# A change to a kernel

A Trainium2 kernel in raw Bass for eight cores. Each change is traced through the code before it is run; then its result is given, and at the end why.

## The reference

~~~python
import math
import jax, jax.numpy as jnp
from jax import lax
import numpy as np
D_MODEL = 1024
BATCH = 16
SEQ = 2048
DEPTH = 1
DEC_BATCH = 8
DEC_SEQ = 2048
PAST_LEN = 128
N_HEADS = 8
HEAD_DIM = 64
V_HEAD_DIM = 2 * HEAD_DIM
QK_WIDTH = 2 * N_HEADS * HEAD_DIM
V_WIDTH = N_HEADS * V_HEAD_DIM
N_FOURIER_GROUPS = 4
FOURIER_GROUP = 128
FOURIER_WIDTH = N_FOURIER_GROUPS * FOURIER_GROUP
IN_WIDTH = 2 * QK_WIDTH + V_WIDTH + FOURIER_WIDTH
N_BRANCHES = 2
D_FF = 4 * D_MODEL
ROPE_THETA = 10000.0
Q_BLOCK = 128
EPS = 1e-6
LAMBDA_STD = 0.1
kernel_name = "gated_diffattn_fnet_encoder"
def rmsnorm(x, g):
    xf = x.astype(jnp.float32)
    y = xf * lax.rsqrt(jnp.mean(xf * xf, axis=-1, keepdims=True) + EPS)
    return (y * g.astype(jnp.float32)).astype(x.dtype)
def rope(x):
    S, Dh = x.shape[2], x.shape[3]
    half = Dh // 2
    freqs = ROPE_THETA ** (-jnp.arange(half, dtype=jnp.float32) * 2.0 / Dh)
    ang = jnp.arange(S, dtype=jnp.float32)[:, None] * freqs[None, :]
    cos, sin = jnp.cos(ang), jnp.sin(ang)
    xf = x.astype(jnp.float32)
    x1, x2 = xf[..., :half], xf[..., half:]
    out = jnp.concatenate([x1 * cos - x2 * sin, x2 * cos + x1 * sin], axis=-1)
    return out.astype(x.dtype)
def diff_attention(q, k, v, lam):
    B, H2, S, Dh = q.shape
    nb = S // Q_BLOCK
    qb = q.reshape(B, H2, nb, Q_BLOCK, Dh).transpose(2, 0, 1, 3, 4)
    scale = Dh ** -0.5
    def block(qblk):
        s = jnp.einsum('bhqd,bhkd->bhqk', qblk, k, preferred_element_type=jnp.float32) * scale
        p = jax.nn.softmax(s, axis=-1).reshape(B, N_HEADS, 2, Q_BLOCK, S)
        a = p[:, :, 0] - lam * p[:, :, 1]
        return jnp.einsum('bhqk,bhkd->bhqd', a.astype(v.dtype), v)
    o = lax.map(block, qb)
    return o.transpose(1, 2, 0, 3, 4).reshape(B, N_HEADS, S, V_HEAD_DIM)
def encoder_layer(x, lambda_init, g_mix, w_in, g_q, g_k, lam_q1, lam_k1, lam_q2, lam_k2,
                  g_sub, w_attn_br, w_four_br, w_gate, b_gate, w_out, g_mlp, w_up, w_down):
    B, S, _ = x.shape
    h = rmsnorm(x, g_mix)
    proj = h @ w_in
    q, k, v, f = jnp.split(proj, [QK_WIDTH, 2 * QK_WIDTH, 2 * QK_WIDTH + V_WIDTH], axis=-1)
    q = rmsnorm(q.reshape(B, S, 2 * N_HEADS, HEAD_DIM), g_q).transpose(0, 2, 1, 3)
    k = rmsnorm(k.reshape(B, S, 2 * N_HEADS, HEAD_DIM), g_k).transpose(0, 2, 1, 3)
    q, k = rope(q), rope(k)
    v = v.reshape(B, S, N_HEADS, V_HEAD_DIM).transpose(0, 2, 1, 3)
    lam = (jnp.exp(jnp.sum(lam_q1.astype(jnp.float32) * lam_k1.astype(jnp.float32)))
           - jnp.exp(jnp.sum(lam_q2.astype(jnp.float32) * lam_k2.astype(jnp.float32)))
           + lambda_init)
    o = diff_attention(q, k, v, lam)
    o = rmsnorm(o, g_sub) * (1.0 - lambda_init)
    o = o.transpose(0, 2, 1, 3).reshape(B, S, V_WIDTH)
    attn_out = o @ w_attn_br
    fg = f.reshape(B, S, N_FOURIER_GROUPS, FOURIER_GROUP).astype(jnp.float32)
    fr = jnp.real(jnp.fft.fft2(fg, axes=(1, 3), norm='ortho')).astype(x.dtype)
    four_out = fr.reshape(B, S, FOURIER_WIDTH) @ w_four_br
    gates = jax.nn.sigmoid((h @ w_gate + b_gate).astype(jnp.float32)).astype(x.dtype)
    gates = gates.reshape(B, S, N_BRANCHES, D_MODEL)
    mixed = gates[:, :, 0] * attn_out + gates[:, :, 1] * four_out
    x = x + mixed @ w_out
    h2 = rmsnorm(x, g_mlp)
    u = jnp.square(jax.nn.relu(h2 @ w_up))
    return x + u @ w_down
def setup_inputs(seed: int = 0) -> dict:
    key = jax.random.key(seed)
    ks = jax.random.split(key, 20)
    f32 = jnp.float32
    def nrm(k, shape, scale):
        return jax.random.normal(k, shape, f32) * scale
    def gain(k, shape):
        return 1.0 + 0.02 * jax.random.normal(k, shape, f32)
    L = DEPTH
    return {
        "x_prompt": jax.random.normal(ks[0], (BATCH, SEQ, D_MODEL), f32),
        "x_sample": jax.random.normal(ks[1], (DEC_BATCH, DEC_SEQ, D_MODEL), f32),
        "g_mix": gain(ks[2], (L, D_MODEL)),
        "w_in": nrm(ks[3], (L, D_MODEL, IN_WIDTH), D_MODEL ** -0.5),
        "g_q": gain(ks[4], (L, HEAD_DIM)),
        "g_k": gain(ks[5], (L, HEAD_DIM)),
        "lam_q1": nrm(ks[6], (L, HEAD_DIM), LAMBDA_STD),
        "lam_k1": nrm(ks[7], (L, HEAD_DIM), LAMBDA_STD),
        "lam_q2": nrm(ks[8], (L, HEAD_DIM), LAMBDA_STD),
        "lam_k2": nrm(ks[9], (L, HEAD_DIM), LAMBDA_STD),
        "g_sub": gain(ks[10], (L, V_HEAD_DIM)),
        "w_attn_br": nrm(ks[11], (L, V_WIDTH, D_MODEL), V_WIDTH ** -0.5),
        "w_four_br": nrm(ks[12], (L, FOURIER_WIDTH, D_MODEL), FOURIER_WIDTH ** -0.5),
        "w_gate": nrm(ks[13], (L, D_MODEL, N_BRANCHES * D_MODEL), D_MODEL ** -0.5),
        "b_gate": nrm(ks[14], (L, N_BRANCHES * D_MODEL), 0.02),
        "w_out": nrm(ks[15], (L, D_MODEL, D_MODEL), D_MODEL ** -0.5),
        "g_mlp": gain(ks[16], (L, D_MODEL)),
        "w_up": nrm(ks[17], (L, D_MODEL, D_FF), D_MODEL ** -0.5),
        "w_down": nrm(ks[18], (L, D_FF, D_MODEL), D_FF ** -0.5),
    }
def reference(x_prompt, x_sample, g_mix, w_in, g_q, g_k, lam_q1, lam_k1, lam_q2, lam_k2,
              g_sub, w_attn_br, w_four_br, w_gate, b_gate, w_out, g_mlp, w_up, w_down):
    yp, ys = x_prompt, x_sample
    for l in range(DEPTH):
        lambda_init = 0.8 - 0.6 * math.exp(-0.3 * l)
        params = (g_mix[l], w_in[l], g_q[l], g_k[l], lam_q1[l], lam_k1[l], lam_q2[l], lam_k2[l],
                  g_sub[l], w_attn_br[l], w_four_br[l], w_gate[l], b_gate[l], w_out[l],
                  g_mlp[l], w_up[l], w_down[l])
        yp = encoder_layer(yp, lambda_init, *params)
        ys = encoder_layer(ys, lambda_init, *params)
    return (yp, ys)
~~~

## The kernel

This version passes the check below. Parts that the changes do not touch are left out, as marked.

~~~python
import math
from contextlib import ExitStack
import numpy as np
import ml_dtypes
import concourse.bass as bass
import concourse.mybir as mybir
from concourse.bass_utils import run_bass_kernel_spmd
F32 = mybir.dt.float32
BF16 = mybir.dt.bfloat16
AF = mybir.ActivationFunctionType
ALU = mybir.AluOpType
AX = mybir.AxisListType
N_CORES = 8
SEQ = 2048
# ... lines 15 to 17 left out
NTC = SEQ // 512
# ... lines 19 to 22 left out
class Instr:
    __slots__ = ("eng", "fn", "deps", "is_dma", "sem", "target", "signal")
    def __init__(self, eng, fn, is_dma=False):
        self.eng = eng
# ... lines 27 to 59 left out
    def op(self, eng, fn, reads=(), writes=()):
# ... lines 61 to 64 left out
    def dma(self, eng, fn, slot, reads=(), writes=()):
# ... lines 66 to 129 left out
NPAIR = 14
O_P = 0
# ... lines 132 to 137 left out
O_H2T = 45568
# ... lines 139 to 141 left out
O_UT = 58880
# ... lines 143 to 151 left out
P_QK = (43008, 45056)
P_T0, P_T1 = 43008, 50688
P_TB = 83456
P_COS, P_SIN = 54784, 75264
LAG = 2
GATE_AT = 150
NSLOT = 166
def ovc(lo, n):
    return [("ov", c) for c in range(lo // CELL, (lo + n + CELL - 1) // CELL)]
def build_program(nseq, debug=False):
# ... lines 162 to 178 left out
    dft_d = din("dft", [2, 128, 4096], BF16)
# ... lines 180 to 183 left out
    wb_g = dscr("wb_g", [4, 128, 4096], BF16)
# ... lines 185 to 192 left out
    h_d = dscr("h_s", [128, 16384], BF16)
    fr_d = dscr("fr_s", [2, 128, 4, SEQ], BF16)
    with ExitStack() as st:
# ... lines 196 to 200 left out
        vecs = sb("vecs", [128, 36], F32)
        lams = sb("lams", [128, 4, 64], F32)
        sm = sb("sm", [128, 32], F32)
        nyq = sb("nyq", [128, 16], BF16)
        ycn = sb("ycn", [128, 4], BF16)
        ov = sb("ov", [128, OVN], BF16)
        ident, blk, rotm, ones, onesm, ccm, nscm, sel1, sel2 = [cmat[:, i, :] for i in range(9)]
        gm, gmlp, bg = vecs[:, 0:8], vecs[:, 8:16], vecs[:, 16:32]
        gq, gk, gsub = vecs[:, 32:33], vecs[:, 33:34], vecs[:, 34:35]
        epsc = sm[:, 0:1]
# ... lines 211 to 216 stand in the diff
            return ov[:, lo:lo + n].bitcast(F32)
        def bank(i):
            return pall[:, i, :]
        def bres(i):
            return ("bank", i)
        def MM(out, lhsT, rhs, start, stop, reads, writes, tp=None):
            if tp is None:
                P.op("pe", lambda e: e.matmul(out, lhsT=lhsT, rhs=rhs, start=start, stop=stop), reads, writes)
            else:
                P.op("pe", lambda e: e.matmul(out, lhsT=lhsT, rhs=rhs, start=start, stop=stop, tile_position=tp), reads, writes)
        def TR(out, in_, reads, writes):
            P.op("pe", lambda e: e.transpose(out, in_, ident), reads + ["cmat"], writes)
        def ACT(out, in_, func, reads, writes, bias=None, scale=None, accum_out=None):
            kw = {}
            if bias is not None:
                kw["bias"] = bias
            if scale is not None:
                kw["scale"] = scale
            if accum_out is not None:
                kw["accum_out"] = accum_out
            P.op("act", lambda e: e.activation(out=out, in_=in_, func=func, **kw), reads, writes)
        def TT(out, in0, in1, op, reads, writes, eng="dve"):
            P.op(eng, lambda e: e.tensor_tensor(out=out, in0=in0, in1=in1, op=op), reads, writes)
        def STT(out, in0, scalar, in1, op0, op1, reads, writes, eng="dve"):
            P.op(eng, lambda e: e.scalar_tensor_tensor(out=out, in0=in0, scalar=scalar, in1=in1, op0=op0, op1=op1), reads, writes)
        def TS1(out, in0, scalar1, op0, reads, writes, eng="dve"):
            P.op(eng, lambda e: e.tensor_scalar(out=out, in0=in0, scalar1=scalar1, scalar2=None, op0=op0), reads, writes)
        def TS2(out, in0, scalar1, scalar2, op0, op1, reads, writes, eng="dve"):
            P.op(eng, lambda e: e.tensor_scalar(out=out, in0=in0, scalar1=scalar1, scalar2=scalar2, op0=op0, op1=op1), reads, writes)
        def CP(out, in_, reads, writes, eng="dve"):
# ... lines 247 to 252 left out
        def DMA(q, out, in_, slot, reads, writes):
            P.dma(q, lambda e: e.dma_start(out=out, in_=in_), slot, reads=reads, writes=writes)
# ... lines 255 to 266 left out
        def conv(dst, src, res, late=None):
            sl = ("cv", ncv[0])
            ncv[0] += 1
            fn = lambda: DMA("pool", dst, src, sl, [], [res])
            if late is None:
# ... lines 272 to 274 left out
        late_list = []
        def conv_qk(n, after):
            hp, w = n // 2, n % 2
            d = wb_qk[hp].rearrange("p (w k n) -> p w k n", w=2, k=8)
            DMA("pool", d[:, w], w_in_r[:, :, w * 1024 + hp * 256:w * 1024 + (hp + 1) * 256], ("cvq", n), after, [("wqk", hp, w)])
        for jp in range(4):
            d = wb_g[jp].rearrange("p (w k n) -> p w k n", w=2, k=8)
            for w in range(2):
                conv(d[:, w], w_gate_r[:, :, w * 1024 + jp * 256:w * 1024 + (jp + 1) * 256], ("wg", jp, w), late_list)
        for ch in range(2):
            conv(wb_at[ch].rearrange("p (k n) -> p k n", k=8), w_attn_r[:, :, ch * 512:(ch + 1) * 512], ("wat", ch), late_list)
        conv(wb_fo.rearrange("p (k n) -> p k n", k=4), w_four_r, ("wfo",), late_list)
        for ch in range(2):
            conv(wb_out[ch].rearrange("p (k n) -> p k n", k=8), w_out_r[:, :, ch * 512:(ch + 1) * 512], ("wout", ch), late_list)
        for fg in range(8):
            conv(wb_up[fg].rearrange("p (k n) -> p k n", k=8), w_up_r[:, :, fg * 512:(fg + 1) * 512], ("wup", fg), late_list)
        for ch in range(2):
            for o in range(4):
                conv(wb_down[ch * 4 + o].rearrange("p (f n) -> p f n", f=8), w_down_r[:, o * 8:(o + 1) * 8, ch * 512:(ch + 1) * 512],
                     ("wdown", ch * 4 + o), late_list)
        for c, c0 in ((0, 2048), (2, 3072), (1, 2560)):
            conv(wb_vf[c].rearrange("p (k n) -> p k n", k=8), w_in_r[:, :, c0:c0 + 512], ("wvf", c), late_list)
# ... lines 297 to 309 stand in the diff
        def rms_rstd(ss_col, rs_col, reads, tagw):
            ACT(sm[:, rs_col:rs_col + 1], sm[:, ss_col:ss_col + 1], AF.Ln, reads + ["sm_eps"], [tagw + "ln"], bias=epsc, scale=1.0 / DM)
            ACT(sm[:, rs_col:rs_col + 1], sm[:, rs_col:rs_col + 1], AF.Exp, [tagw + "ln"], [tagw], scale=-0.5)
        cur = [0]
        events = {}
        def at(slot, fn):
            assert slot >= cur[0], (slot, cur[0])
            events.setdefault(slot, []).append(fn)
# ... lines 318 to 321 left out
        def wadd(key, src, ncols, reads, q, view=None):
            windex[key] = len(wlist)
            wlist.append((src, ncols, reads, q, view))
        def wchunk_fill(s, qc):
            for ch in range(2):
                wadd((s, qc, "at", ch), wb_at[ch], 4096, [("wat", ch)], "sp")
            wadd((s, qc, "fo"), wb_fo, 4096, [("wfo",)], "sp")
            for ch in range(2):
                wadd((s, qc, "out", ch), wb_out[ch], 4096, [("wout", ch)], "sp")
            for fg in range(8):
# ... lines 332 to 350 stand in the diff
            if i < 3:
                return
            while any(r not in P.writer for r in reads):
                late_list.pop(0)()
            b = i % NRING
            lo = O_RING + b * 4096
            dst = ovb(lo, ncols)
            if view is not None:
                dst = dst.rearrange(view[0], **view[1])
            DMA(q, dst, src, ("ring", b, q), reads, [("ring", b)])
        def wpump():
            while wnext[0] < len(wlist):
                i = wnext[0]
                if i >= NRING and wrel.get(i - NRING, 1 << 30) > cur[0] - LAG:
# ... lines 365 to 369 left out
        def wuse(key):
            i = windex[key]
            while wnext[0] <= i:
                j = wnext[0]
                assert j < NRING or (j - NRING) in wrel, (key, j)
                wissue(j)
                wnext[0] += 1
            return O_RING + (i % NRING) * 4096, [("ring", i % NRING)]
        def wdone(key):
            wrel[windex[key]] = cur[0]
        fill = [None, 0.0]
        def run_fill(credit):
            while fill[0] is not None and credit > 0:
                try:
                    c = next(fill[0])
                except StopIteration:
                    fill[0] = None
                    fill[1] = 0.0
                    return 0.0
                credit -= c
                fill[1] -= c
            return credit
        bcnt = [0]
        def nb():
            b = bcnt[0] % 8
            bcnt[0] += 1
            return b
        fcnt = [0]
        def fb():
# ... lines 399 to 405 stand in the diff
            for j in range(8):
                if j % 4 == 0:
                    wlo, wr = wuse((s, qc, "at", j // 4))
                bA = fb()
                for hh in range(8):
                    MM(bank(bA), ovb(wlo + hh * 512 + (j % 4) * 128, 128), ovb(oto + hh * 512, 512), hh == 0, hh == 7,
                       ovc(oto + hh * 512, 512) + wr, [bres(bA)])
                    if hh == 3:
                        yield 4
                o_s0 = O_UT + j * 2048
                TT(ovf(o_s0, 1024), bank(bA), ovf(o_s0, 1024), ALU.mult, [bres(bA)] + ovc(o_s0, 1024), ovc(o_s0, 1024))
                if j % 4 == 3:
                    wdone((s, qc, "at", j // 4))
                yield 4
            DMA("pool", ovf(O_X1, 8192).rearrange("p (t d) -> p t d", t=4), x_d[r0:r0 + 512, :].rearrange("(t p) d -> p t d", p=128),
                "x1", [], ovc(O_X1, 8192))
            wlo, wr = wuse((s, qc, "fo"))
            for j in range(8):
                bB = fb()
                for g in range(4):
                    MM(bank(bB), ovb(wlo + g * 1024 + j * 128, 128), ovb(O_FRC + g * 512, 512), g == 0, g == 3,
                       ovc(O_FRC + g * 512, 512) + wr, [bres(bB)])
                o_s0, o_s1 = O_UT + j * 2048, O_UT + j * 2048 + 1024
                TT(ovf(o_s1, 1024), bank(bB), ovf(o_s1, 1024), ALU.mult, [bres(bB)] + ovc(o_s1, 1024), ovc(o_s1, 1024))
                TT(ovb(O_MIX + j * 512, 512), ovf(o_s0, 1024), ovf(o_s1, 1024), ALU.add, ovc(o_s0, 2048), ovc(O_MIX + j * 512, 512))
                yield 4
            wdone((s, qc, "fo"))
# ... lines 433 to 452 left out
            for tt in range(4):
                for ch in range(2):
                    wlo, wr = wo[ch]
# ... lines 456 to 462 left out
                    TT(ovf(xo, 1024), bank(b), ovf(xo, 1024), ALU.add, [bres(b)] + ovc(xo, 1024), ovc(xo, 1024))
                    if tt == 3:
                        wdone((s, qc, "out", ch))
                    yield 4
                d_norm(tt)
                if tt >= 1:
                    d_tr(tt - 1)
                    yield 2
            yield 16
            d_tr(3)
            yield 6
            for fg in range(8):
                wlo, wr = wuse((s, qc, "up", fg))
                for f4 in range(4):
                    f = fg * 4 + f4
                    b = fb()
                    for k in range(8):
                        MM(bank(b), ovb(wlo + k * 512 + f4 * 128, 128),
                           ovb(O_H2T, 4096).rearrange("p (t k c) -> p t k c", t=4, k=8)[:, :, k, :], k == 0, k == 7,
                           ovc(O_H2T, 4096) + wr, [bres(b)])
                        if k == 3:
                            yield 4
                    rl = O_RL + (f % 4) * 512
                    if f % 2 == 0:
                        ACT(ovb(rl, 512), bank(b), AF.Relu, [bres(b)], ovc(rl, 512))
                    else:
                        TS1(ovb(rl, 512), bank(b), 0.0, ALU.max, [bres(b)], ovc(rl, 512))
                    TT(ovb(O_UT + f * 512, 512), ovb(rl, 512), ovb(rl, 512), ALU.mult, ovc(rl, 512), ovc(O_UT + f * 512, 512))
# ... lines 491 to 496 stand in the diff
                    for o in range(4):
                        wlo, wr = wuse((s, qc, "down", ch * 4 + o))
                        for f8 in range(8):
                            f = o * 8 + f8
                            MM(bank(b), ovb(O_UT + f * 512 + tt * 128, 128), ovb(wlo + f8 * 512, 512), f == 0, f == 31,
                               ovc(O_UT + f * 512, 512) + wr, [bres(b)])
                            if f8 == 3:
                                yield 4
                        if tt == 3:
                            wdone((s, qc, "down", ch * 4 + o))
                        if o < 3:
                            yield 4
                    xo = O_X1 + tt * 2048 + ch * 1024
                    TT(ovf(xo, 1024), bank(b), ovf(xo, 1024), ALU.add, [bres(b)] + ovc(xo, 1024), ovc(xo, 1024))
                    yield 4
# ... lines 512 to 517 stand in the diff
            DMA("sp", ovb(O_KD[i], 2048), k_d[h], ("kd", i), [("ks", h)], ovc(O_KD[i], 2048))
        def load_v(h):
# ... lines 520 to 532 stand in the diff
            it = slot_item(i)
            if it is None:
                return
            kind, h, kt = it
            sl, bi = i % 2, h % 2
            if kind == "u":
                for m in range(2):
                    rows = slice(64 * m, 64 * m + 64)
                    MM(bank(2 * sl + m), ov[rows, O_KD[bi] + kt * 128:O_KD[bi] + (kt + 1) * 128], ov[rows, O_QD[bi]:O_QD[bi] + 512], True, True,
                       ovc(O_KD[bi] + kt * 128, 128) + ovc(O_QD[bi], 512), [bres(2 * sl + m)])
            elif kind == "c":
                for part in range(2):
                    for m, sel in ((0, sel1), (1, sel2)):
                        rows = slice(64 * m, 64 * m + 64)
                        MM(bank(2 * sl + m), sel[rows, :], ov[rows, O_LH + part * 512:O_LH + part * 512 + 512], part == 0, part == 1,
                           ovc(O_LH + part * 512, 512) + ["cmat"], [bres(2 * sl + m)])
            else:
                ms_mm(2 * sl)
        def ms_mm(b):
            MM(bank(b), onesm, ovb(O_SQ, 512), True, False, ovc(O_SQ, 512) + ["cmat"], [bres(b)])
            MM(bank(b), onesm, ovb(O_E, 512), False, True, ovc(O_E, 512) + ["cmat"], [bres(b)])
# ... lines 554 to 561 stand in the diff
                return
            kind, h, kt = it
            sl = i % 2
            if kind == "u":
                lo = plo(gp0 + 8 * h + kt // 2)
                u = kt % 2
                ACT(ovb(lo, 2048).rearrange("p (m u c) -> p m u c", m=2, u=2)[:, :, u, :], pall[:, 2 * sl:2 * sl + 2, :], AF.Exp,
                    [bres(2 * sl), bres(2 * sl + 1)], ovc(lo + u * 512, 512) + ovc(lo + 1024 + u * 512, 512), scale=0.125)
            elif kind == "c":
                ACT(ovf(O_L1, 2048).rearrange("p (m c) -> p m c", m=2), pall[:, 2 * sl:2 * sl + 2, :], AF.Ln,
                    [bres(2 * sl), bres(2 * sl + 1)], ovc(O_L1, 2048))
                TT(ovf(O_L2, 1024), ovf(O_L1, 1024), ovf(O_L2, 1024), ALU.subtract, ovc(O_L1, 2048), ovc(O_L2, 1024))
            else:
                ms_act(2 * sl)
        def sums(gp, j):
            lo = plo(gp)
            for g in range(4):
                MM(pall[32 * g:32 * g + 32, B_S, :], ones[:, 0:32], ovb(lo + g * 512, 512), j == 0, j == 7,
                   ovc(lo + g * 512, 512) + ["cmat"], [bres(B_S)], tp=(0, 32 * g))
        def cstep(step):
            if step == 0:
                CP(ovb(O_LH, 512), bank(B_S), [bres(B_S)], ovc(O_LH, 512))
                TT(ovb(O_LH + 512, 512), bank(B_S), ovb(O_LH, 512), ALU.subtract, [bres(B_S)] + ovc(O_LH, 512), ovc(O_LH + 512, 512))
            else:
                ACT(ovf(O_L2, 1024), ovf(O_L2, 1024), AF.Exp, ovc(O_L2, 1024), ovc(O_L2, 1024))
                TS1(ovb(O_C, 1024).rearrange("p (u c) -> p u c", u=2), ovf(O_L2, 1024).unsqueeze(1).to_broadcast([128, 2, 512]), neglam, ALU.mult,
                    ovc(O_L2, 1024) + ["neglam"], ovc(O_C, 1024))
                ACT(ovb(O_E, 512), ovf(O_L1, 1024), AF.Exp, ovc(O_L1, 1024) + ["sm_lneps"], ovc(O_E, 512), bias=lneps, scale=2.0)
        def comb(gp):
# ... lines 591 to 593 left out
        def pv(h, gp, j):
            lo = plo(gp)
            for u in range(2):
                kt = 2 * j + u
                MM(bank(B_O), ovb(O_V[h % 2] + kt * 128, 128), ovb(lo + u * 512, 512), kt == 0, kt == 15,
                   ovc(O_V[h % 2], 2048) + ovc(lo + u * 512, 512), [bres(B_O)])
        def fin(h, qc, step):
            if step == 0:
                CP(ovf(O_OB, 1024), bank(B_O), [bres(B_O)], ovc(O_OB, 1024))
            elif step == 1:
                TT(ovb(O_SQ, 512), ovf(O_OB, 1024), ovf(O_OB, 1024), ALU.mult, ovc(O_OB, 1024), ovc(O_SQ, 512), eng="pool")
            else:
                lo = O_OT[qc % 2] + h * 512
                STT(ovb(lo, 512), ovf(O_OB, 1024), gsub8, ovf(O_RS, 1024), ALU.mult, ALU.mult,
                    ovc(O_OB, 1024) + ovc(O_RS, 1024) + ["gsub8"], ovc(lo, 512))
        gbanks = (6, 7, 0, 1, 2, 3)
        def gate_tile(s, qc, g):
            j, gi = g // 2, g % 2
            wlo, wr = wuse((s, qc, "g", j // 2))
            b = gbanks[g % 6]
            for k in range(8):
                MM(bank(b), ovb(wlo + gi * 2048 + k * 256 + (j % 2) * 128, 128),
                   ovb(O_H2T, 4096).rearrange("p (t k c) -> p t k c", t=4, k=8)[:, :, k, :], k == 0, k == 7,
                   ovc(O_H2T, 4096) + wr, [bres(b)])
            lo = O_UT + g * 1024
            ACT(ovf(lo, 1024), bank(b), AF.Sigmoid, [bres(b), "vecs"], ovc(lo, 1024), bias=bg[:, 8 * gi + j:8 * gi + j + 1], scale=1.0)
            if g % 4 == 3:
                wdone((s, qc, "g", j // 2))
        def run_events():
# ... lines 623 to 676 stand in the diff
                    it = slot_item(i - 3) if i >= 3 else None
                    if it is not None and it[0] == "u":
                        sums(gp0 + 8 * it[1] + it[2] // 2, it[2] // 2)
                wpump()
                cur[0] += 1
        def x_at(s, t):
            return 49664 + t * 2048 if s > 0 and t < 2 else P_X[t % 3]
        def hb_at(s, t):
            return (53760, 43520)[t] if s > 0 and t < 2 else P_HB[t % 2]
        def x_load(s, t):
            lo = x_at(s, t)
            DMA("sp", ovf(lo, 2048), x_d[s * SEQ + t * 128:s * SEQ + (t + 1) * 128, :], ("xa", lo), [], ovc(lo, 2048))
        def a0_norm(s, t):
            i = t % 2
            lo, hl = x_at(s, t), hb_at(s, t)
            xa, c_xa = ovf(lo, 2048), ovc(lo, 2048)
            hb, c_hb = ovb(hl, 1024), ovc(hl, 1024)
            ACT(hb, xa, AF.Square, c_xa, c_hb + [("ssx", i)], accum_out=sm[:, 10 + i:11 + i])
            rms_rstd(10 + i, 12 + i, [("ssx", i)], "rsx%d" % i)
            TS1(hb, xa, sm[:, 12 + i:13 + i], ALU.mult, c_xa + ["rsx%d" % i], c_hb)
        def prep(s):
            def rope_load():
                DMA("sp", ovf(P_COS, 4096), rope_d[:, 0, :], "cos", [], ovc(P_COS, 4096))
                DMA("sp", ovf(P_SIN, 4096), rope_d[:, 1, :], "sin", [], ovc(P_SIN, 4096))
# ... lines 701 to 729 left out
            def proj(t, c):
                wlo, wr = wuse((s, "vf", c))
                if s == 0:
                    i = windex[(s, "vf", c)]
                    wr = wr + [("ringh", i, 0), ("ringh", i, 1)]
# ... lines 735 to 781 left out
            for t in range(NT):
                if t + 2 < NT:
                    a0_norm(s, t + 2)
                    if t + 5 < NT:
                        x_load(s, t + 5)
# ... lines 787 to 801 left out
                elif t < 12:
                    proj(t, 0)
                    proj(t, 2)
                    proj(t, 1)
                elif t == 15:
                    for c in (0, 2, 1):
                        for t4 in range(12, 16):
                            proj(t4, c)
                        wdone((s, "vf", c))
                        cur[0] += LAG
# ... lines 812 to 818 stand in the diff
                        conv_qk(n, ovc(P_HT + t * 1024, 1024))
                cur[0] += 1
            cur[0] += LAG
            wpump()
            O_YC, O_YS, O_WS = 47104, 47616, 48128
# ... lines 824 to 831 stand in the diff
                yield 1
                CP(ycn[:, :], pall[:, bn, 0:4], [bres(bn)], ["ycn"])
                yield 2
                for g in range(4):
                    MM(pall[:, bn2, g:g + 1], ccm, ycn[:, g:g + 1], True, True, ["ycn", "cmat"], [bres(bn2)])
                for g in range(4):
                    CP(frT[:, g, 1024:1025], pall[:, bn2, g:g + 1], [bres(bn2)], frc(g, 1024, 1))
                yield 1
                for rnd in (1, 0):
# ... lines 841 to 847 stand in the diff
                            if rnd == 1:
                                srcs = ((2, y), (4 if y == 0 else 3, 1 - y))
                                for i, (a, tab) in enumerate(srcs):
                                    for t in range(4):
                                        MM(bank(b), ovb(u_at(a, t) + g * 128, 128), ovb(wlo + tab * 2048 + t * 512, 512), i == 0 and t == 0, i == 1 and t == 3,
                                           ovc(u_at(a, t), 512) + wr, [bres(b)])
                                        if t % 2 == 1:
                                            yield 2
                            else:
                                for cl in range(2):
                                    for t in range(4):
                                        MM(pall[:, b, cl * 256:(cl + 1) * 256], ovb(u_at(cl, t) + g * 128, 128),
                                           ovb(wlo + cl * 2048 + y * 1024 + t * 256, 256), t == 0, t == 3, ovc(u_at(cl, t), 512) + wr, [bres(b)])
                                    yield 2
                            if y == 0:
                                CP(ovb(O_YC, 512), bank(b), [bres(b)], ovc(O_YC, 512), eng="act")
                            else:
                                CP(ovb(O_YS, 512), bank(b), [bres(b)], ovc(O_YS, 512), eng="dve")
                        yield 3
                        MM(bank(6), ccm, ovb(O_YC, 512), True, True, ovc(O_YC, 512) + ["cmat"], [bres(6)])
                        MM(bank(7), nscm, ovb(O_YS, 512), True, True, ovc(O_YS, 512) + ["cmat"], [bres(7)])
                        CP(ovf(O_WS, 1024), bank(7), [bres(7)], ovc(O_WS, 1024), eng="act")
# ... lines 870 to 872 left out
                        if rnd == 1:
                            TT(frT[:, g, 1:2048:4], bank(6), ws, ALU.add, rd, wrc)
                            yield 2
                            TT(frT[:, g, 2047:0:-4], bank(6), ws, ALU.subtract, rd, wrc)
# ... lines 877 to 897 left out
            def stA(n):
                h, which, tc = n // 8, (n // 4) % 2, n % 4
                wlo, wr = wuse((s, "qk", h // 2))
# ... lines 901 to 916 left out
            def stD(n):
                o_rs = o_rs_[n % 4]
                ACT(ovf(o_rs, 1024), bank(bs_[n]), AF.Ln, [bres(bs_[n]), "sm_eps"], ovc(o_rs, 1024), bias=epsc, scale=1.0)
                ACT(ovf(o_rs, 1024), ovf(o_rs, 1024), AF.Exp, ovc(o_rs, 1024), ovc(o_rs, 1024), scale=-0.5)
            def stE(n):
                gvec = gq if (n // 4) % 2 == 0 else gk
                o_rs, o_xn = o_rs_[n % 4], o_xn_[n % 2]
                STT(ovb(o_xn, 512), bank(bz_[n]), gvec, ovf(o_rs, 1024), ALU.mult, ALU.mult,
                    [bres(bz_[n]), "vecs"] + ovc(o_rs, 1024), ovc(o_xn, 512))
                o_t1 = o_t1_[n % 2]
                ca, cr = cosT(n % 4)
                TT(ovf(o_t1, 1024), ovb(o_xn, 512), ca, ALU.mult, ovc(o_xn, 512) + cr, ovc(o_t1, 1024), eng="pool")
            def stF(n):
# ... lines 930 to 932 left out
                MM(bank(br), rotm, ovb(o_xn, 512), True, True, ovc(o_xn, 512) + ["cmat"], [bres(br)])
            def stG(n):
                tc = n % 4
                dst = P_QK[(n // 4) % 2] + tc * 512
                o_rs, o_xn, o_t1 = o_rs_[n % 4], o_xn_[n % 2], o_t1_[n % 2]
                sa, sr = sinT(tc)
                TT(ovf(o_rs, 1024), bank(br_[n]), sa, ALU.mult, [bres(br_[n])] + sr, ovc(o_rs, 1024))
                TT(ovb(dst, 256), ovf(o_t1, 512), ovf(o_rs, 512), ALU.add, ovc(o_t1, 1024) + ovc(o_rs, 1024), ovc(dst, 512))
                TT(ovb(dst + 256, 256), ovf(o_t1 + 512, 512), ovf(o_rs + 512, 512), ALU.add,
                   ovc(o_t1, 1024) + ovc(o_rs, 1024), ovc(dst, 512), eng="pool")
            def qk_store(n):
                h, which = n // 8, (n // 4) % 2
# ... lines 945 to 951 stand in the diff
                while dft is not None and dcr > 0:
                    c = next(dft, None)
                    if c is None:
                        dft = None
                    else:
                        dcr -= c
                if tau < NU:
# ... lines 959 to 974 left out
                    conv_qk(4 + tau // 8, ovc(P_PREP, 256))
                elif s == 0 and late_list and tau % 6 == 3:
                    late_list.pop(0)()
                if tau == 28:
                    load_qk(0, 0)
                if tau == 36:
                    load_qk(1, 0)
# ... lines 982 to 999 stand in the diff
            wpump()
            cur[0] += 1
        assert not events and wnext[0] == len(wlist)
        yres = [("y", s, tc) for s in range(nseq) for tc in range(NTC)]
        P.op("sp", lambda e: None, yres, [])
        P.op("pool", lambda e: None, yres, [])
        P.emit()
    return nc
def _consts():
# ... lines 1009 to 1043 left out
    dft = np.stack([
# ... lines 1045 to 1051 left out
_CACHE = {}
def _run(xs, weights, nseq, debug=False):
    if "consts" not in _CACHE:
        _CACHE["consts"] = _consts()
    cmat, rope, dft, nyq = _CACHE["consts"]
# ... lines 1057 to 1061 left out
    vecs = np.zeros((128, 36), np.float32)
# ... lines 1063 to 1065 left out
    vecs[:, 32] = np.tile(g_q, 2)
    vecs[:, 33] = np.tile(g_k, 2)
    vecs[:, 34] = g_sub
    lams = np.ascontiguousarray(np.broadcast_to(np.stack([lq1, lk1, lq2, lk2])[None], (128, 4, 64))).astype(np.float32)
# ... lines 1070 to 1094 left out
~~~

## The check

Each version is built for the chip and then run in the instruction-level simulator with its race detector on. The run must end, and the outputs must be finite and agree with the reference within bounds. A version can fail by a data race, a semaphore race, a deadlock, NaN or inf, wrong values, a read of memory that it has not written, or a refusal by the build. The simulator fills memory that was never written with NaN and refuses most reads of bytes that still belong to an earlier tile.

## Change 1, to the kernel above

~~~diff
--- before.py
+++ after.py
@@ -211,6 +211,7 @@
         lneps = sm[:, 3:4]
         neglam = sm[:, 1:2]
         gsub8 = sm[:, 2:3]
+        nbg = lams[:, 0, 0:16]
         def ovb(lo, n):
             return ov[:, lo:lo + n]
         def ovf(lo, n):
@@ -297,13 +298,14 @@
         P.op("dve", lambda e: e.memset(epsc, EPS), [], ["sm_eps"])
         P.op("dve", lambda e: e.memset(lneps, math.log(EPS)), [], ["sm_lneps"])
         lt = ovf(0, 256)
-        TT(lt[:, 0:64], lams[:, 0, :], lams[:, 1, :], ALU.mult, ["lams"], ovc(0, 256))
+        TT(lt[:, 0:64], lams[:, 0, :], lams[:, 1, :], ALU.mult, ["lams"], ovc(0, 256) + ["nbg"])
         TT(lt[:, 64:128], lams[:, 2, :], lams[:, 3, :], ALU.mult, ["lams"], ovc(0, 256))
         P.op("dve", lambda e: e.reduce_sum(out=sm[:, 4:5], in_=lt[:, 0:64], axis=AX.X), ovc(0, 256), ["sm_l0"])
         P.op("dve", lambda e: e.reduce_sum(out=sm[:, 5:6], in_=lt[:, 64:128], axis=AX.X), ovc(0, 256), ["sm_l1"])
         ACT(sm[:, 6:8], sm[:, 4:6], AF.Exp, ["sm_l0", "sm_l1"], ["sm_e"])
         TT(sm[:, 8:9], sm[:, 7:8], sm[:, 6:7], ALU.subtract, ["sm_e"], ["sm_d"])
         P.op("dve", lambda e: e.tensor_scalar_add(out=neglam, in0=sm[:, 8:9], scalar1=-LAMBDA_INIT), ["sm_d"], ["neglam"])
+        TS1(nbg, bg, -1.0, ALU.mult, ["vecs", "sm_l0", "sm_l1"], ["nbg"])
         P.op("dve", lambda e: e.tensor_scalar_mul(out=gsub8, in0=gsub, scalar1=1.0 - LAMBDA_INIT), ["vecs"], ["gsub8"])
         gm_bc = gm.unsqueeze(2).to_broadcast([128, 8, 128])
         gmlp_bc = gmlp.unsqueeze(2).to_broadcast([128, 8, 128])
@@ -332,19 +334,26 @@
                 wadd((s, qc, "up", fg), wb_up[fg], 4096, [("wup", fg)], "sp")
             for i in range(8):
                 wadd((s, qc, "down", i), wb_down[i], 4096, [("wdown", i)], "sp")
+        def wgates(s, qc):
+            for jp in range(4):
+                wadd((s, qc, "g", jp), wb_g[jp], 4096, [("wg", jp, 0), ("wg", jp, 1)], "sp")
         for s in range(nseq):
             for c in (0, 2, 1):
                 wadd((s, "vf", c), wb_vf[c], 4096, [("wvf", c)], "sp")
-            wadd((s, "dft"), dft_d[1], 4096, [], "sp")
+            if s > 0:
+                wadd((s, "dft"), dft_d[1], 4096, [], "sp")
             for hp in range(4):
                 wadd((s, "qk", hp), wb_qk[hp], 4096, [("wqk", hp, 0), ("wqk", hp, 1)], "sp")
-            for qc in range(NTC):
-                if qc > 0:
-                    wchunk_fill(s, qc - 1)
-                elif s > 0:
-                    wchunk_fill(s - 1, NTC - 1)
-                for jp in range(4):
-                    wadd((s, qc, "g", jp), wb_g[jp], 4096, [("wg", jp, 0), ("wg", jp, 1)], "sp")
+            if s == 0:
+                wadd((s, "dft"), dft_d[1], 4096, [], "sp")
+                wgates(0, 0)
+            else:
+                wchunk_fill(s - 1, NTC - 1)
+            for qc in range(1, NTC):
+                if s > 0 or qc > 1:
+                    wgates(s, qc - 1)
+                wchunk_fill(s, qc - 1)
+            wgates(s, NTC - 1)
         wchunk_fill(nseq - 1, NTC - 1)
         def wissue(i):
             src, ncols, reads, q, view = wlist[i]
@@ -399,7 +408,36 @@
             b = 6 + fcnt[0] % 2
             fcnt[0] += 1
             return b
-        def chunk_fill(s, qc):
+        state = {"up": True, "dft": False}
+        def gate_fill(s, qc):
+            def g_late(j):
+                lo = O_UT + j * 2048
+                P_ = ovc(lo, 2048)
+                ACT(ovf(lo, 2048), ovf(lo, 2048), AF.Ln, P_, P_, bias=1.0)
+                ACT(ovf(lo, 2048), ovf(lo, 2048), AF.Exp, P_, P_, scale=-1.0)
+            for g in range(16):
+                j, gi = g // 2, g % 2
+                wlo, wr = wuse((s, qc, "g", j // 2))
+                b = fb()
+                for k in range(8):
+                    MM(bank(b), ovb(wlo + gi * 2048 + k * 256 + (j % 2) * 128, 128),
+                       ovb(O_H2T, 4096).rearrange("p (t k c) -> p t k c", t=4, k=8)[:, :, k, :], k == 0, k == 7,
+                       ovc(O_H2T, 4096) + wr, [bres(b)])
+                    if k == 3:
+                        yield 4.5
+                lo = O_UT + g * 1024
+                ACT(ovf(lo, 1024), bank(b), AF.Exp, [bres(b), "nbg"], ovc(lo, 1024), bias=nbg[:, 8 * gi + j:8 * gi + j + 1], scale=-1.0)
+                TS1(ovf(lo, 1024), ovf(lo, 1024), 1e30, ALU.min, ovc(lo, 1024), ovc(lo, 1024), eng="pool")
+                if g % 4 == 3:
+                    wdone((s, qc, "g", j // 2))
+                yield 4.5
+                if g % 2 == 1 and g >= 3:
+                    g_late(j - 1)
+            g_late(7)
+        def chunk_fill(s, qc, gates):
+            state["up"] = False
+            if gates:
+                yield from gate_fill(s, qc)
             r0 = s * SEQ + qc * 512
             oto = O_OT[qc % 2]
             DMA("sp", ovb(O_FRC, 2048).rearrange("p (g t) -> p g t", g=4), fr_d[s % 2, :, :, qc * 512:(qc + 1) * 512], "frc", [("frd", s % 2)], ovc(O_FRC, 2048))
@@ -491,6 +529,7 @@
                     if f4 == 3:
                         wdone((s, qc, "up", fg))
                     yield 4
+            state["up"] = True
             for ch in range(2):
                 for tt in range(4):
                     b = fb()
@@ -512,6 +551,7 @@
             DMA("pool", y_d[r0:r0 + 512, :].rearrange("(t p) d -> p t d", p=128),
                 ovf(O_X1, 8192).rearrange("p (t d) -> p t d", t=4), "yst", ovc(O_X1, 8192), [("y", s, qc)])
         FILL_COST = 8 * 12 + 64 + 6 + 16 + 6 + 256 + 256
+        GATE_COST = 144
         def load_qk(h, qc):
             i = h % 2
             DMA("sp", ovb(O_QD[i], 512), q_d[h][:, qc * 512:(qc + 1) * 512], ("qd", i), [("qs", h)], ovc(O_QD[i], 512))
@@ -520,13 +560,14 @@
             i = h % 2
             DMA("sp", ovb(O_V[i], 2048), v_d[h].rearrange("p k d -> p (k d)"), ("v", i), [("vs", h // 4)], ovc(O_V[i], 2048))
         B_S, B_O = 4, 5
+        NH = 8 * NTC
         def slot_item(i):
             h, u = i // 18, i % 18
             if u == 4:
-                return ("c", h - 1, 0) if 1 <= h <= 8 else None
+                return ("c", h - 1, 0) if 1 <= h <= NH else None
             if u == 5:
-                return ("m", h - 2, 0) if 2 <= h <= 8 else None
-            if h >= 8:
+                return ("m", h - 2, 0) if 2 <= h <= NH else None
+            if h >= NH:
                 return None
             return ("u", h, u if u < 4 else u - 2)
         def prod(i):
@@ -554,8 +595,9 @@
         def ms_act(b):
             ACT(ovf(O_RS, 1024), bank(b), AF.Ln, [bres(b)], ovc(O_RS, 1024))
             ACT(ovf(O_RS, 1024), ovf(O_RS, 1024), AF.Exp, ovc(O_RS, 1024), ovc(O_RS, 1024), scale=-0.5)
+        early = [i * 2048 for i in range(8)] + [O_UT + i * 2048 for i in range(6)]
         def plo(gp):
-            return O_P + (gp % NPAIR) * 2048
+            return early[gp % NPAIR] if gp < 32 else O_P + (gp % NPAIR) * 2048
         def cons(i, gp0):
             it = slot_item(i)
             if it is None:
@@ -623,54 +665,77 @@
             for fn in events.pop(cur[0], ()):
                 fn()
         pairs = [0]
-        def attention(s, qc):
+        def attention(s, dft):
             base = cur[0]
             gp0 = pairs[0]
-            pairs[0] += 64
-            for h in range(8):
-                b = base + 18 * h
-                if h >= 1:
-                    at(b + 5, lambda h=h: load_v(h))
-                if h + 1 < 8 and h >= 1:
-                    at(b, lambda h=h: load_qk(h + 1, qc))
+            pairs[0] += 8 * NH
+            for H in range(NH):
+                b = base + 18 * H
+                qc, h = H // 8, H % 8
+                last = H == NH - 1
+                if H >= 1:
+                    at(b + 5, lambda H=H: load_v(H % 8))
+                    if H + 1 < NH:
+                        at(b, lambda H=H: load_qk((H + 1) % 8, (H + 1) // 8))
                 at(b + 20, lambda: cstep(0))
                 at(b + 24, lambda: cstep(1))
                 for j in range(8):
-                    gp = gp0 + 8 * h + j
-                    t = b + 25 + ((5 * j) // 4 if h < 7 else j)
+                    gp = gp0 + 8 * H + j
+                    t = b + 25 + (j if last else (5 * j) // 4)
                     at(t, lambda gp=gp: comb(gp))
                     at(t + 2, lambda h=h, gp=gp, j=j: pv(h, gp, j))
-                if h < 7:
+                if not last:
                     steps = ((0, 37), (1, 38), (2, 42))
                 else:
                     steps = ((0, 35), (1, 36), (2, 42))
                     at(b + 40, lambda: (ms_mm(B_O), ms_act(B_O)))
                 for stp, dt in steps:
-                    at(b + dt, lambda h=h, stp=stp: fin(h, qc, stp))
-            at(base + 128, lambda: DMA("sp", ovb(O_H2T, 4096), h_d[:, qc * 4096:(qc + 1) * 4096], "hc", [("hd",)], ovc(O_H2T, 4096)))
-            if qc + 1 < NTC:
-                at(base + 127, lambda: load_qk(0, qc + 1))
-                at(base + 146, lambda: load_qk(1, qc + 1))
-                at(base + 147, lambda: load_v(0))
-            elif s + 1 < nseq:
-                at(base + 143, lambda: (x_load(s + 1, 0), x_load(s + 1, 1)))
-                at(base + 159, lambda: a0_norm(s + 1, 0))
-                at(base + 162, lambda: a0_norm(s + 1, 1))
+                    at(b + dt, lambda h=h, stp=stp, qc=qc: fin(h, qc, stp))
+            def h_load(qc):
+                assert state["up"] and (s > 0 or state["dft"])
+                DMA("sp", ovb(O_H2T, 4096), h_d[:, qc * 4096:(qc + 1) * 4096], "hc", [("hd",)], ovc(O_H2T, 4096))
+            for qc in range(NTC):
+                at(base + 144 * qc + (78 if s == 0 and qc == 0 else 128), lambda qc=qc: h_load(qc))
+            base3 = base + 144 * (NTC - 1)
+            if s + 1 < nseq:
+                at(base3 + 143, lambda: (x_load(s + 1, 0), x_load(s + 1, 1)))
+                at(base3 + 159, lambda: a0_norm(s + 1, 0))
+                at(base3 + 162, lambda: a0_norm(s + 1, 1))
             prod(0)
             prod(1)
             credit = 0.0
-            for i in range(NSLOT):
+            for i in range(144 * (NTC - 1) + NSLOT):
+                qc = min(i // 144, NTC - 1)
+                li = i - 144 * qc
+                end = GATE_AT - 1 if qc == NTC - 1 else 143
+                first = s == 0 and qc == 0
                 cons(i, gp0)
                 run_events()
-                if i < GATE_AT:
-                    if late_list and i % 11 == 0:
+                if li == 0 and qc > 0:
+                    assert fill[0] is None
+                    g = s > 0 or qc > 1
+                    fill[0] = chunk_fill(s, qc - 1, g)
+                    fill[1] = float(FILL_COST + (GATE_COST if g else 0))
+                    credit = 0.0
+                if first and li == 0:
+                    fill[0], fill[1] = dft, 1e6
+                if first and li == 72:
+                    assert fill[0] is None
+                    state["dft"] = True
+                if first and li == 91:
+                    fill[0], fill[1], credit = gate_fill(0, 0), float(GATE_COST), 0.0
+                if li <= end:
+                    if late_list and li % 11 == 0:
                         late_list.pop(0)()
-                    if fill[0] is not None and i >= 4:
-                        credit = run_fill(credit + fill[1] / max(1, GATE_AT - 1 - i) if i < GATE_AT - 1 else 1e9)
+                    if fill[0] is not None and (li >= 4 or qc > 0):
+                        if first and li < 72:
+                            credit = run_fill(credit + 2.4)
+                        else:
+                            credit = run_fill(credit + fill[1] / max(1, end - li) if li < end else 1e9)
                 else:
-                    if i == GATE_AT:
+                    if li == GATE_AT:
                         assert fill[0] is None
-                    gate_tile(s, qc, i - GATE_AT)
+                    gate_tile(s, qc, li - GATE_AT)
                 if i % 2 == 1:
                     prod(i + 1)
                     prod(i + 2)
@@ -812,7 +877,8 @@
                         wpump()
                 vdone(t)
                 if t == 5:
-                    DMA("sp", ovb(P_TB, 4096), dft_d[0], "tb", [], ovc(P_TB, 4096))
+                    if s > 0:
+                        DMA("sp", ovb(P_TB, 4096), dft_d[0], "tb", [], ovc(P_TB, 4096))
                     rope_load()
                 if s == 0 and t in (3, 9):
                     for n in ((0, 1) if t == 3 else (2, 3)):
@@ -824,8 +890,11 @@
             frT = ovb(P_FR, 8192).rearrange("p (g t) -> p g t", g=4)
             def frc(g, lo, n):
                 return ovc(P_FR + g * 2048 + lo, n)
+            tb = P_TB if s > 0 else P_QK[0]
             def dft_gen():
                 bn, bn2 = 6, 7
+                if s == 0:
+                    DMA("sp", ovb(tb, 4096), dft_d[0], "tb", [], ovc(tb, 4096))
                 for g in range(4):
                     for t in range(4):
                         MM(pall[:, bn, g:g + 1], ovb(u_at(0, t) + g * 128, 128), nyq[:, 0:1], t == 0, t == 3, ovc(u_at(0, t), 512) + ["nyq"], [bres(bn)])
@@ -841,7 +910,7 @@
                     if rnd == 1:
                         wlo, wr = wuse((s, "dft"))
                     else:
-                        wlo, wr = P_TB, ovc(P_TB, 4096)
+                        wlo, wr = tb, ovc(tb, 4096)
                     for g in range(4):
                         for y in range(2):
                             b = 6 + y
@@ -945,7 +1014,7 @@
                 i = (n // 4) % 2
                 dd, nm = (q_d, "qs") if which == 0 else (k_d, "ks")
                 DMA("sp", dd[h], ovb(P_QK[i], 2048), ("qkst", i), ovc(P_QK[i], 2048), [(nm, h)])
-            dft = dft_gen()
+            dft = dft_gen() if s > 0 else None
             dcr = 0.0
             for tau in range(NU + 3):
                 dcr += 2.6
@@ -982,18 +1051,16 @@
                 wpump()
                 cur[0] += 1
             assert dft is None
+            return dft_gen() if s == 0 else None
         for s in range(nseq):
-            prep(s)
-            for qc in range(NTC):
-                if qc == 0:
-                    load_v(0)
-                attention(s, qc)
-                if qc + 1 == NTC:
-                    while events:
-                        run_events()
-                        cur[0] += 1
-                fill[0] = chunk_fill(s, qc)
-                fill[1] = float(FILL_COST)
+            dft = prep(s)
+            load_v(0)
+            attention(s, dft)
+            while events:
+                run_events()
+                cur[0] += 1
+            fill[0] = chunk_fill(s, NTC - 1, False)
+            fill[1] = float(FILL_COST)
         while fill[0] is not None:
             run_events()
             run_fill(8.0)
~~~

### Trace

1. The diff, hunk by hunk.
 - `nbg = lams[:, 0, 0:16]` is a new view over an input tile.
 - The setup adds "nbg" to the writes of the first lambda product and adds `TS1(nbg, bg, -1.0, ...)`.
 - The ring order moves sequence 0's dft table behind qk, with `wgates` before each chunk's weights.
 - `gate_fill` is new, in banks 6/7 and `O_UT`. `chunk_fill` gains `gates`, and `state["up"]` is added.
 - `GATE_COST = 144`, `NH = 32`, and `slot_item` spans all heads.
 - `plo` uses `early` for gp < 32.
 - `attention` becomes one run of 144*3+166 = 598 slots. Its chunk fills for qc > 0 start at `li == 0`.
 - Sequence 0's DFT moves into attention, with its table at `P_QK[0]`.
 - The driver loop calls attention once per sequence.

2. `nbg`. Is `lams[:, 0, 0:16]` still needed when it is overwritten? Its only printed reader is the first TT. The new TS1 reads "sm_l0", which follows from that product, and the product also names "nbg" as written. The view is F32, 16 wide, and `bg` is `vecs[:, 16:32]`, also 16 wide. Closed.

3. Gate arithmetic. The first ACT gives exp(-(z+b)), from `scale=-1.0` and the negated bias. Pool clamps it to 1e30 in SBUF, which is legal, since Pool is barred only from PSUM. `g_late` then takes Ln(1+e) and Exp(-.), which is the sigmoid. Tile g lies at `O_UT + g*1024`, g = 2j+gi, and the consumer reads `O_UT + j*2048` and +1024. `g_late(0)` follows g=3, and `g_late(7)` ends the run. All eight j are covered.

4. Ring order for sequence 0: vf, qk, dft, gates 0, chunk 0, gates 1, chunk 1, gates 2, chunk 2, gates 3. Uses: qk in prep, dft from slot 4, gates 0 from slot 91, chunk 0 from slot 144, then `gate_fill` before each later chunk, and `gate_tile` at slots 582 to 597. The last chunk's weights follow the next sequence's qk, as its fill runs in the next attention. The orders agree.

5. Early pairs. Pairs 8 to 13 go to `O_UT` to 58880+12288 = 71168, below `P_SIN` 75264. The last early pair is 31 (H=3, j=7), with comb at 54+25+8 = 87 and pv at 89. `gate_fill`, which writes `O_UT`, starts at 91. Pair 36 returns to offset 16384 around slot 82, after the DFT's required end at 72. For a later sequence gp0 = 256, so `early` is not used. Closed.

6. DFT in attention. Credit is 68 slots (4 to 71) at 2.4, or 163.2. The printed yields are 4, plus 4*(16+3+2) = 84, plus 4*(8+3) = 44, or 132. Some yields lie in left-out lines, so the assertion at 72 cannot be fully summed; about 31 remain for them. The table at 43008..47104 ends where `O_YC` starts, and `O_H2T` (45568) is reloaded only at slot 78. Whether an attention buffer lies in 43008..45568 is in left-out lines.

7. H2T reload. With gates the cost is 844, and work before the down phase is 588, about slot 100 of 144. Without gates it is 444 of 700, about slot 91. Both precede `h_load` at 128, so `state["up"]` holds.

8. Attention outputs. When does `chunk_fill` first read head 7 of its chunk, and when is that head written? For H=7, b = base+126. It is not `last`, so `steps = ((0, 37), (1, 38), (2, 42))`. Step 2 writes `O_OT[qc % 2] + h * 512` at base+168, which is qc=1, li=24. Its pv for j=7 is at 126+25+8+2 = 161, li=17. So at li=0 head 7's output does not exist.

9. Case with gates, for example qc=2. Credit per slot is 844/143 = 5.90. Cumulative credit at li=23 is about 141.6, and `gate_fill` costs 16*9 = 144, so the generator stops at its last gate yield. At li=24 it passes 144, and `run_events()` has already issued fin step 2 in that slot. The first `at` matmuls are therefore issued after the write. The margin is exact, but it closes.

10. Case without gates: s=0, qc=1. `g = s > 0 or qc > 1` is False, so `fill[0] = chunk_fill(0, 0, False)`. The guard `(li >= 4 or qc > 0)` is true at li=0. Credit is 700/143 = 4.9. The generator issues the FRC load and goes straight to `for j in range(8)`. hh 0 to 3 are issued, `yield 4` leaves 0.9, and hh 4 to 7 are issued in the same slot, 144. hh=7 reads `ovb(oto + 7*512, 512)`, written only at slot 168.

11. Could the dependency records mend this? A read recorded before the write becomes a WAR edge: fin at 168 waits for the matmul. The matmul waits only for earlier writers of those cells. Head 6 is safe only from b+42 = 108+42 = 150, li=6, so it too is missed by the first matmuls. At 4.9 per slot and 8 per j, about fifteen slots' worth of j=0..7 run by li=13, so all eight output tiles take a bad head 7, and the early ones a bad head 6.

12. Before the change the fill began after slot 166 of the attention, with `i >= 4` letting the leftover event at 168 run at slot 2. The new guard drops that wait for the gateless chunk.

13. What bytes does slot 144 read? It is the first chunk, so `O_OT[0]` has had no head 7. The address of `O_OT` is left out. `P_SIN = 75264` is exactly the end of `O_UT` (58880+16384), where a buffer first written during attention could lie. Prep leaves `ovf(P_SIN, 4096)` there, fp32 sine values. If `O_OT[0]` is there, bf16 columns 3584..4095 take the low half of each fp32 word as a number. About one pattern in 256 has an all-ones exponent, so NaN or inf enters the matmul. If the cells held bf16 prep data instead, the result would be finite but wrong; if unwritten, they hold the simulator's NaN.

14. Weighing. The tight places in steps 6 and 9 do not fail on printed lines. The certain fault is in step 10: the fill for chunk 0 uses head 7 (and partly head 6) before `fin` writes them, on every schedule and with all hazards ordered, so it is not a race or a deadlock. The forecast is NaN or inf from leftover fp32 bits in `O_OT[0]`, with finite wrong values as the close alternative.

Verdict before the run: it produces NaN or inf (chance of passing: 4 in 100).

### Result

The version produced NaN or inf.

~~~text
NonfiniteError: sb_ov has 148 nan elements, 0.225830078125%
~~~

## Trying a fix

Step 10 found it. The message's 148 NaN are 0.2258% of 65536, one 128 by 512 operand: a head of `O_OT[0]` read at slot 144. Head 6 arrives at slot 150, head 7 at 168. The gateless fill must start at `li` 24, after that slot's events.

~~~diff
--- before.py
+++ after.py
@@ -728,5 +728,5 @@
                     if late_list and li % 11 == 0:
                         late_list.pop(0)()
-                    if fill[0] is not None and (li >= 4 or qc > 0):
+                    if fill[0] is not None and li >= (4 if qc == 0 else 24 if s == 0 and qc == 1 else 0):
                         if first and li < 72:
                             credit = run_fill(credit + 2.4)
~~~

Slot 168 runs `fin` step 2 for head 7 before the fill's first matmul, so both late heads are recorded as written. The remaining 119 slots carry 700 units at 5.88 each; the 444 units before the down phase end near `li` 100, before `h_load` at 128. Gated chunks keep their start. The remaining risk is a second fault hidden by the first, such as an overlap at `P_QK[0]` during the moved DFT, whose neighbours are in left-out lines. Chance of passing: 80 in 100.

The patched version passed the check.

The run confirms that the late start clears the fault, though the patched version was not run on a chip. The patch cures it: in slot 168 `run_events()` comes before the fill, so head 7 is written first. It gives up the overlap of chunk 0's fill with slots 144 to 167. The gated chunks still rest on pacing alone, that is on 144 units of gate work at about 5.9 units or fewer a slot; a start bound or assertion could guard them too.

## Why change 1 failed

The rule is read-after-write and comes from the code: dependencies follow issue order, so a matmul issued before `fin` waits for no later write, and a chip would use the same stale bytes. Before the change, attention ended after 166 slots and the next one's `i >= 4` let the event due at 168 run first. The chunk boundary at slot 144, with the guard's `qc > 0`, removed that protection, and the gateless chunk had no gate work in its place.

The trace in hindsight. The forecast of NaN or inf was right. Step 10 decided it, with steps 8 and 11 giving the slots of the late writes.

Step 11 is false in "about fifteen slots' worth of j=0..7 run by li=13". The last `at` matmuls follow 60 units of yields, and 60/4.895 is 12.3, so they issue in the thirteenth slot, `li` 12. Its conclusion stands.

Step 13 rested on a guess, since the address of `O_OT` is left out. The message fits leftover fp32 bits but does not show that they are `P_SIN` data.

Step 6 left the DFT total and the attention buffers in 43008..45568 open, and step 9 found a narrow margin with gates. The patched version changes neither and passed, which settles both for the simulator.

To carry over. When a generator's work is moved across the boundary between two chunks, compute the first slot at which it reads each input for every variant, including the one that skips a leading phase. Compare that slot with the event that issues the last write.
